# A change to a kernel

A Trainium2 kernel in Tile. Each change is traced through the code before it is run; then its result is given, and at the end why.

## The inputs

From the reference program:

~~~python
D_MODEL = 1024
BATCH = 1
SEQ = 1024
DEPTH = 1
DEC_BATCH = 1
DEC_SEQ = 64
PAST_LEN = 1024
CHUNK = 64
EPS = 1e-6
N_BRANCH = 3
POOL_WINDOWS = (2, 4, 8, 16)
POOL_GROUPS = 4
POOL_GW = D_MODEL // 8
D_A = POOL_GROUPS * POOL_GW
POOL_HIST = 16 - 1
SGU_LEN = 128
SGU_GROUPS = 4
D_B = D_MODEL // 2
SGU_GW = D_B // SGU_GROUPS
GLA_HEADS = 4
GLA_DK = D_MODEL // 2 // GLA_HEADS
GLA_DV = D_MODEL // GLA_HEADS
D_CK = GLA_HEADS * GLA_DK
D_CV = GLA_HEADS * GLA_DV
GLA_RANK = 16
GLA_NORMALIZER = 16.0
GLA_BLOCK = CHUNK // 4
SPLIT_SIZES = (D_A, D_A, D_B, D_B, D_B, D_CK, D_CK, D_CV, D_CV, GLA_RANK, N_BRANCH * D_MODEL)
D_IN = 2 * D_A + 3 * D_B + 2 * D_CK + 2 * D_CV + GLA_RANK + N_BRANCH * D_MODEL
kernel_name = "hybrid_pool_sgu_gla_streaming_step"
_drawn_inputs = setup_inputs
def setup_inputs(seed: int = 0) -> dict:
    key = jax.random.key(seed)
    ks = jax.random.split(key, 26)
    nrm = lambda k, shape, s: jax.random.normal(k, shape, jnp.float32) * s
    D = D_MODEL
    return {
        "x_prompt": nrm(ks[0], (BATCH, SEQ, D), 1.0),
        "x_sample": nrm(ks[1], (DEC_BATCH, DEC_SEQ, D), 1.0),
        "state_pool": nrm(ks[2], (DEPTH, DEC_BATCH, POOL_HIST, D_A), 1.0),
        "state_gla": nrm(ks[3], (DEPTH, DEC_BATCH, GLA_HEADS, GLA_DK, GLA_DV), 1.0),
        "c_prompt": nrm(ks[4], (BATCH, D), 1.0),
        "c_sample": nrm(ks[5], (DEC_BATCH, D), 1.0),
        "ada_w": nrm(ks[6], (DEPTH, D, 3 * D), 0.3 * D ** -0.5),
        "ada_b": nrm(ks[7], (DEPTH, 3 * D), 0.1),
        "pre_norm_g": 1.0 + nrm(ks[8], (DEPTH, D), 0.05),
        "post_norm_g": 1.0 + nrm(ks[9], (DEPTH, D), 0.05),
        "w_in": nrm(ks[10], (DEPTH, D, D_IN), D ** -0.5),
        "pool_w": nrm(ks[11], (DEPTH, POOL_GROUPS, POOL_GW, POOL_GW), POOL_GW ** -0.5),
        "pool_scale": 1.0 + nrm(ks[12], (DEPTH, D_A), 0.1),
        "sgu_norm_g": 1.0 + nrm(ks[13], (DEPTH, D_B), 0.05),
        "sgu_w": nrm(ks[14], (DEPTH, SGU_GROUPS, SGU_LEN, SGU_LEN), SGU_LEN ** -0.5),
        "sgu_b": 1.0 + nrm(ks[15], (DEPTH, SGU_GROUPS, SGU_LEN), 0.1),
        "gla_wa2": nrm(ks[16], (DEPTH, GLA_RANK, D_CK), GLA_RANK ** -0.5),
        "gla_ba": nrm(ks[17], (DEPTH, D_CK), 0.1),
        "gla_norm_g": 1.0 + nrm(ks[18], (DEPTH, GLA_DV), 0.05),
        "w_oa": nrm(ks[19], (DEPTH, D_A, D), D_A ** -0.5),
        "w_ob": nrm(ks[20], (DEPTH, D_B, D), D_B ** -0.5),
        "w_oc": nrm(ks[21], (DEPTH, D_CV, D), D_CV ** -0.5),
        "w_out": nrm(ks[22], (DEPTH, D, D), D ** -0.5),
    }
def setup_inputs(seed=0):
    import zlib
    import numpy as np
    out = dict(_drawn_inputs(seed))
    spreads = {}
    factors = {'state_pool': 5.544,
     'post_norm_g': 5.346,
     'pool_scale': 5.594,
     'sgu_b': 5.31,
     'gla_norm_g': 8.0}
    for name, (base, spread) in spreads.items():
        noise = np.random.default_rng([zlib.crc32(name.encode()), seed]).standard_normal(out[name].shape)
        drawn = base * np.exp(spread * noise) if base else spread * noise
        out[name] = __import__('jax').numpy.asarray(drawn.astype(out[name].dtype))
    for name, factor in factors.items():
        out[name] = (out[name] * factor).astype(out[name].dtype)
    return out
~~~

## The kernel

This version passes the check below. Parts that the changes do not touch are left out, as marked.

~~~python
from collections import deque
from contextlib import ExitStack
from itertools import cycle
import concourse.bass as bass
import concourse.tile as tile
from concourse import mybir
from concourse._compat import with_exitstack
F32 = mybir.dt.float32
F32R = mybir.dt.float32r
BF16 = mybir.dt.bfloat16
U8 = mybir.dt.uint8
AF = mybir.ActivationFunctionType
# ... lines 13 to 15 left out
P = 128
D = 1024
KB = D // P
# ... lines 19 to 21 left out
PC = TH + SH
# ... lines 23 to 28 left out
O_Q, O_K, O_VC, O_GC, O_ZLR, O_GM = 2560, 3072, 3584, 4608, 5632, 5648
UC = 256
# ... lines 31 to 37 left out
ROLES = {
    "q": [0], "k": [1], "bc": [2], "v": [3, 4], "ktok": [5], "qd": [6], "att": [7],
    "X": [8, 9, 11], "osb": [8, 7], "kd": [10], "gc": [10, 5], "s0": [2, 11],
    "vh": [0, 1], "vhlo": [2, 9], "ktoklo": [10], "a": [3], "alo": [4],
}
QUARTERS = (((0, 0),), ((0, 1),), ((1, 0), (1, 1)), (), ((1, 1),), (), ((0, 1),))
PLAIN = ("B11", "B21")
PRODUCTS = ("B11", "T2", "T1", "B21", "T3", "T4", "B22")
H_PLACES = (
# ... lines 47 to 53 left out
class InOrder:
    def __init__(self, tc, eng, cur):
        self._tc, self._eng, self._cur, self._last = tc, eng, cur, None
    def __getattr__(self, name):
        f = getattr(self._eng, name)
        def call(*args, **kw):
            if self._eng not in self._cur["chain"]:
                return f(*args, **kw)
            with self._tc.issue_after(self._last.ins) if self._last else ExitStack():
# ... lines 63 to 66 left out
def tile_hybrid_pool_sgu_gla_step(
    ctx: ExitStack,
# ... lines 69 to 73 left out
    c_prompt,
    c_sample,
# ... lines 76 to 101 left out
):
    nc = tc.nc
    cur = {"chain": (nc.tensor, nc.sync)}
    act, dve, pool, pe, sp = (
        InOrder(tc, e, cur) for e in (nc.scalar, nc.vector, nc.gpsimd, nc.tensor, nc.sync)
    )
    adaw, win, woa, wob, woc, wout = ada_w[0], w_in[0], w_oa[0], w_ob[0], w_oc[0], w_out[0]
# ... lines 109 to 112 left out
    wstack = ExitStack()
    wpool = wstack.enter_context(tc.tile_pool(name="wpool", bufs=1, side="right"))
    hpool = ctx.enter_context(tc.tile_pool(name="hpool", bufs=1))
    psum = ctx.enter_context(tc.tile_pool(name="psum", bufs=1, space=PSUM))
    first = ExitStack()
    c1pool = first.enter_context(tc.tile_pool(name="c1pool", bufs=1))
    serial = [0]
    def nm(base):
        serial[0] += 1
        return f"{base}_{serial[0]}"
    def const(shape, dt, name):
        return cpool.tile(shape, dt, name=name, tag=name, bufs=1)
# ... lines 125 to 128 left out
    def stage(name, dt):
        return bpool.tile([P, BLK], dt, name=nm(name), tag="s", bufs=9)
# ... lines 131 to 138 left out
    def taker(places, make=slot):
        it = iter(places)
        held = []
        def take(name, dt=F32R):
            held.append(next(it))
            return make(held[-1], dt)
        take.held = held
        return take
    def ring(places, make=xslot):
        return taker(cycle(places), make)
    cur["blk"] = ring(range(NX))
    latest = {}
    def behind():
        es = ExitStack()
        for i in latest.values():
            es.enter_context(tc.issue_after(i.ins))
        return es
    def ahead():
        return tc.high_priority(AHEAD) if cur["ahead"] else behind()
# ... lines 158 to 164 left out
    third = psum.tile([P, 2, 512], F32, name="third", tag="third", bufs=1)
    def apsum():
        return psum.tile([P, 512], F32, name=nm("aps"), tag="aps", bufs=2)
    pair_ps = [psum.tile([P, 2, 512], F32, name=f"sps{i}", tag=f"sps{i}", bufs=1) for i in range(2)]
    pair_turn = [0]
    def spsum():
        pair_turn[0] += 1
        return pair_ps[1 - pair_turn[0] % 2]
    def halves(ap):
        return ap.rearrange("p (c n) -> p c n", c=2)
    cf = const([P, NCF], F32, "cf")
    one = cf[:, 0:P]
    recip = cf[:, P : P + 64].rearrange("p (g w) -> p g w", g=4)
    ident = cf[:, P + 64 :]
# ... lines 179 to 188 stand in the diff
    pscale = const([P, 4], F32, "pscale")
    glag = const([P, 2], F32, "glag")
# ... lines 191 to 198 stand in the diff
    ada_col = cols[:, 0:24]
    preg_col = cols[:, 24:32]
    ba_col = cols[:, 42:46]
    def condition():
        ps = apsum()
        c = cols[:, 46:62]
        pe.transpose(ps[:, 0:16], crows, ident[0:16, 0:16])
        dve.tensor_copy(c, ps[:, 0:16])
        act.activation(th_c, c, AF.Tanh, scale=0.5)
        dve.scalar_tensor_tensor(ccv, th_c, 1.0, c, op0=ALU.add, op1=ALU.mult)
# ... lines 209 to 219 stand in the diff
            (rows[36:38, :], gla_norm_g),
            (rows[38:42, :], sgu_norm_g),
            (rows[42:46, :], gla_ba),
        )
    def columns():
        ps = apsum()
        pe.transpose(ps[:, 0:46], rows, ident[0:46, 0:46])
        dve.tensor_copy(cols[:, 0:46], ps[:, 0:46])
        dve.tensor_scalar(pscale, cols[:, 32:36], 0.5, None, op0=ALU.mult)
        dve.tensor_scalar(glag, cols[:, 36:38], 0.5 * P ** -0.5, None, op0=ALU.mult)
    def rstd_of(dst, ss, n, scale, rowsn=P):
        dve.tensor_scalar(dst[:rowsn, :n], ss, scale, EPS, op0=ALU.mult, op1=ALU.add)
        return pool.tensor_tensor(dst[:rowsn, :n], dst[:rowsn, :n], nhalf[:rowsn, :n], op=ALU.pow)
    z_q = [dram([P, 2 * PC], f"z_q{i}") for i in range(4)]
# ... lines 234 to 236 left out
    z_v = [[dram([P, 4, 256], f"z_v{i}_{j}") for j in range(2)] for i in range(4)]
# ... lines 238 to 247 left out
    def put_later(dst, src):
        later.append([LATER, dst, src])
    def dma(dst, src):
        if cur.get("in order"):
            with tc.issue_after(latest[sp].ins) if sp in latest else ExitStack():
                latest[sp] = sp.dma_start(dst, src)
        else:
            sp.dma_start(dst, src)
    def tick(steps=1):
        for e in later:
            e[0] -= steps
        while later and later[0][0] <= 0:
            _, dst, src = later.pop(0)
            dma(dst, src)
    def store(dst, pc, t):
        put_later(dst[:, pc * PC : (pc + 1) * PC], t)
# ... lines 264 to 268 left out
    hx = taker(range(18))
    def x_load(*rows):
        for i in rows:
            m = NS if i == 8 else P
            xt = [hx("x", F32), hx("x", F32)]
            for j in range(2):
                sp.dma_start(xt[j][:m, 0:512], x_src(i)[:, j * 512 : (j + 1) * 512])
            xs.append((xt, m))
    def x_norm(tiles):
        for xt, m in tiles:
            ss = small(2)
            for j in range(2):
                latest[act] = act.activation(
                    scratch()[:m, :], xt[j][:m, 0:512], AF.Square, accum_out=ss[:m, j : j + 1]
                )
            r = small(1)
# ... lines 285 to 291 stand in the diff
        hi, lo = dst
        if hi_eng is act:
            latest[hi_eng] = act.copy(hi, src)
        else:
            latest[hi_eng] = hi_eng.tensor_copy(hi, src)
        latest[lo_eng] = lo_eng.tensor_sub(lo, src, hi.bitcast(F32))
    places = {n: [] for n in PRODUCTS}
    Hb = {n: [None] * 4 for n in PRODUCTS}
    def late(name, dt=F32):
        return const1([P, 512], dt, "late", 4)
    xst = late("xst").rearrange("p (k n) -> p k n", k=KB)
    def x_sample_t():
        xt = xs[0][0]
        ps = apsum()
        for k in range(KB):
            pe.transpose(
                ps[:, k * NS : (k + 1) * NS],
                xt[k // 4][:NS, (k % 4) * P : (k % 4 + 1) * P],
                ident[:NS, :NS],
# ... lines 311 to 318 stand in the diff
                xs[1 + 4 * p + i][0][k // 4][:, (k % 4) * P : (k % 4 + 1) * P],
                ident,
            )
        t = xT[k, p] = slot((42 + 2 * k + p) % NH)[:, 0:TH]
        if k % 2:
# ... lines 324 to 333 stand in the diff
                    act.activation(
                        q[:, 0:TH], xT[k, p], AF.Identity,
                        scale=mod_a[:, k, 0:1], bias=mod_b[:, k, 0:1],
                    )
                else:
                    dve.tensor_scalar(
                        q[:, 0:TH], xT[k, p], mod_a[:, k, 0:1], mod_b[:, k, 0:1],
                        op0=ALU.mult, op1=ALU.add,
                    )
                act.activation(
# ... lines 344 to 352 stand in the diff
        def put(name, src, he, le):
            hl = (alloc(name), alloc(name))
# ... lines 355 to 387 stand in the diff
            w = (slot(10 + 8 * q + k) if q else stage("adaw", F32))[:, 0:512]
            out.append(w)
            sp.dma_start(
                w.rearrange("p (s c) -> p s c", s=2),
                adaw[k * P : (k + 1) * P, 0 : 2 * D].rearrange("p (s c) -> p s c", s=2)[
                    :, :, q * UC : (q + 1) * UC
                ],
            )
        return out
    accs = {}
    def ada_row(q, ks=range(KB)):
# ... lines 399 to 423 stand in the diff
            ma = mod_a[:, ks, s]
            dve.tensor_add(mod_b[:, ks, s], v[:, 0:2, s], ada_col[:, ks])
            dve.scalar_tensor_tensor(
                ma, v[:, 2:4, s], 1.0, ada_col[:, 8 + 2 * q : 10 + 2 * q], op0=ALU.add, op1=ALU.add
            )
            dve.tensor_mul(ma, ma, preg_col[:, ks])
    def ada_gate():
        for j in range(2):
            accs = [const1([P, 512], F32, "late", 4) for _ in range(2)]
            for k in range(KB):
                w = const1([P, 512], F32, "late", 4)
                sp.dma_start(
# ... lines 436 to 438 left out
                for s in range(2):
                    if k == 0:
                        dve.tensor_scalar(
                            accs[s][:, 0:512], w[:, 0:512], cc[:, k, s : s + 1], None, op0=ALU.mult
                        )
                    else:
                        dve.scalar_tensor_tensor(
                            accs[s][:, 0:512],
                            w[:, 0:512],
                            cc[:, k, s : s + 1],
                            accs[s][:, 0:512],
# ... lines 450 to 454 left out
            sp.dma_start(
# ... lines 456 to 459 left out
            sp.dma_start(
                pg[:, 0:512], post_norm_g[0:1, j * 512 : (j + 1) * 512].broadcast_to([P, 512])
            )
            for s in range(2):
                ps = apsum()
                pe.matmul(ps, one, accs[s][:, 0:512], start=True, stop=True)
                g = accs[s]
# ... lines 467 to 470 left out
                sp.dma_start(z_gate[s][j], g[:, 0:512])
                yield 2.0
    def whl(name, tag):
        return wpool.tile(
            [P, 512], F32R, name=nm(name), tag=tag, bufs=NW
        )
    turn = [0]
    def w_split(src, nkk):
        hi = whl("hi", "whi")[:, 0 : nkk * P].rearrange("p (k c) -> p k c", c=P)
        lo = whl("lo", "wlo")[:, 0 : nkk * P].rearrange("p (k c) -> p k c", c=P)
        turn[0] += 1
        with ahead():
            act.copy(hi, src)
            dve.tensor_sub(lo, src, hi.bitcast(F32))
        return hi, lo
    def w_raw(src, c0, nkk):
        v = src.rearrange("(k two p) n -> two p k n", two=2, p=P)
        raw = []
        for j in range(2):
            r = wpool.tile([P, 4, UC], F32, name=nm("raw"), tag="wraw", bufs=NRAW)
# ... lines 491 to 497 stand in the diff
        def A(i, j):
            return raw[j][:, :nkk, i * P : (i + 1) * P]
        def sf(a, b, sub, e):
            t = wpool.tile([P, 4, P], F32, name=nm("sf"), tag="wsf", bufs=3)
            t = t[:, :nkk, :]
# ... lines 503 to 509 stand in the diff
            hi, lo = w
            bh, bl = Bb[name][kk]
            kw = {"skip_group_check": not first}
            for c in range(2):
                o = ps[:, c, 0:CH]
                cs = slice(c * CH, (c + 1) * CH)
                pe.matmul(o, hi[:, kk, :], bh[:, cs], start=(first and kk == 0), stop=False, **kw)
                pe.matmul(o, hi[:, kk, :], bl[:, cs], start=False, stop=False, **kw)
            for c in range(2):
                cs = slice(c * CH, (c + 1) * CH)
                pe.matmul(
                    ps[:, c, 0:CH], lo[:, kk, :], bh[:, cs], start=False, stop=(kk == nkk - 1), **kw
                )
        def product(ps, w, name, first):
            w = w_split(w, nkk)
            for kk in range(nkk):
                step(ps, w, name, kk, first)
        def view(t):
            return halves(t[:, off : off + PC])
        (pA, pB), pC = pair_ps, third
# ... lines 530 to 536 stand in the diff
                feed(kk)
                for ps, w, name in zip((pA, pB, pC), ws, ("B11", "T2", "T1")):
                    step(ps, w, name, kk, True)
            feed(nkk)
            p1 = stage("p1", F32)
            act.copy(view(p1), vA)
            yield nkk
            dve.tensor_add(view(u), view(p1), vB)
            act.copy(vB, view(u))
            act.copy(view(c22), vC)
            yield nkk
            yield nkk
        else:
            product(pA, A(0, 0), "B11", True)
            yield nkk
            yield from finish_unit()
            act.copy(vB, vA)
            product(pB, s2, "T2", False)
            act.copy(view(u), vB)
            yield nkk
            product(pC, s1, "T1", True)
            act.copy(view(c22), vC)
            yield nkk
        def out(i, ps):
            direct = getattr(post, "direct", None)
            if direct:
                direct(i, 0, ps)
            else:
# ... lines 565 to 583 stand in the diff
            yield nkk
        unfinished.append((rest(), blk_now))
    unfinished = []
    def finish_unit():
        while unfinished:
            g, own = unfinished.pop()
            for _ in range(2):
                now, cur["blk"] = cur["blk"], own
                c = next(g)
# ... lines 593 to 596 left out
    cm = const([P, NCM], U8, "cm")
    eye_m = cm[:, 448 : 448 + P]
    up_m = cm[:, 448 + P : 448 + 2 * P]
    def late_consts():
# ... lines 601 to 603 left out
        for i in range(2):
            mt = blk("mask")[:, 0 : NCM // 2]
            ms_ = slice(i * NCM // 2, (i + 1) * NCM // 2)
            sp.dma_start(mt, cst_mask[:, ms_])
            pool.tensor_copy(cm[:, ms_], mt)
        sp.dma_start(plw, pool_w[0].rearrange("g c d -> c g d"))
        sp.dma_start(
# ... lines 611 to 613 left out
        ps = apsum()
        wt = blk("sguw")
        sp.dma_start(
            wt[:, 0:512].rearrange("p (g j) -> p g j", g=4), sgu_w[0].rearrange("g i j -> i g j")
        )
        for g in range(4):
            pe.transpose(ps[:, g * P : (g + 1) * P], wt[:, g * P : (g + 1) * P], ident)
# ... lines 621 to 626 left out
        sp.dma_start(ht[:HIST, 0:512], state_pool[0, 0])
        ps = apsum()
        for g in range(4):
            pe.transpose(
                ps[:, g * HIST : (g + 1) * HIST],
                ht[:HIST, g * P : (g + 1) * P],
                ident[:HIST, :HIST],
            )
        dve.tensor_copy(hist_s, ps[:, 0 : 4 * HIST].rearrange("p (g t) -> p g t", g=4))
    def decay_in():
        wa2 = late("wa2", F32R)[0:96, :]
        w3 = blk("w3")
        for i in range(6):
            sp.dma_start(w3[16 * i : 16 * i + 16, 0:512], gla_wa2[0])
        wz = blk("wz")[:, 0:P].rearrange("p (k n) -> p k n", k=KB)
        sp.dma_start(wz, win[:, O_ZLR : O_ZLR + 16].rearrange("(k p) n -> p k n", p=P))
        yield
        act.copy(wa2, w3[0:96, 0:512])
        dve.tensor_sub(wa2[64:96, :], w3[64:96, 0:512], wa2[64:96, :].bitcast(F32))
        wzs = const1([P, KB, 32], F32R, "once")
        act.copy(wzs[:, :, 0:16], wz)
        dve.tensor_sub(wzs[:, :, 16:32], wz, wzs[:, :, 0:16].bitcast(F32))
        yield wa2, wzs
    def decay(din):
        with behind():
            wa2, wzs = next(din)
        acc = []
        for terms in ((("B11", 0),), (("B21", 1),), (("T1", 0), ("B22", 1))):
            ps = (*pair_ps, third)[len(acc)]
            n = 0
            for name, odd in terms:
                for kk in range(4):
                    for part in Hb[name][kk]:
                        for c in range(2):
                            pe.matmul(
                                ps[0:32, c, 0:CH],
                                wzs[:, 2 * kk + odd, :],
# ... lines 664 to 668 left out
            acc.append(ps[0:32, :, 0:CH])
            if len(acc) == 1:
                d = blk("zd")[0:32, 0:PC]
                act.copy(halves(d), acc[0])
                yield 2.0
        z3 = []
        for p in range(2):
# ... lines 676 to 678 left out
            for q, zq in zip(zz, (z[:, 0:TH], z[:, TH:PC])):
                act.copy(q[0:32, :], zq)
                act.copy(q[64:96, :], zq)
                dve.tensor_sub(q[32:64, :], zq, q[0:32, :].bitcast(F32))
            z3.append(zz)
        yield 7.0
        def soft(items):
            ats = []
            for src, dst, bias in items:
                n = dst.shape[1]
                at = blk("at")[:, 0:n]
                act.activation(at, src, AF.Abs, bias=bias)
                dve.tensor_scalar(dst, src, bias, 0.0, op0=ALU.add, op1=ALU.min)
                ats.append(at)
# ... lines 693 to 697 left out
            for at, (src, dst, bias) in zip(ats, items):
                dve.tensor_sub(dst, dst, at)
        for pair in range(2):
            items, las = [], []
            for head in (2 * pair, 2 * pair + 1):
                for p in range(2):
                    ps = apsum()
# ... lines 705 to 709 left out
                    items.append((ps, la, ba_col[:, head : head + 1]))
                    las.append((head, p, la))
# ... lines 712 to 721 left out
        ps = apsum()
        items = []
        las = blk("las")[:, 0 : 4 * NS]
        for head in range(4):
# ... lines 726 to 734 left out
            items.append((ps[:, hs], las[:, hs], ba_col[:, head : head + 1]))
# ... lines 736 to 744 left out
    def win_unit(c0, post, off=0):
        return s_unit(win, c0, Hb, 4, post, off)
    def keep(dst):
        def post(i, p, t):
            store(dst[i], p, t[:, 0:PC])
        return post
    def post_v(head):
        def post(i, p, t):
            ps = apsum()
            for c in range(4):
                pe.transpose(ps[:, c * P : (c + 1) * P], t[:, c * P : (c + 1) * P], ident)
            vt = blk("vt")
            act.copy(vt[:, 0:512], ps)
            put_later(
                z_v[head][p][:, :, i * P : (i + 1) * P],
                vt[:, 0:512].rearrange("p (c d) -> p c d", c=4),
            )
            ps = apsum()
            pe.transpose(ps[:SH, 0:P], t[:, TH:PC], ident)
            vs = const1([SH, P], F32, "row", 2)
            act.copy(vs, ps[:SH, 0:P])
            put_later(z_vs[head][p * SH : (p + 1) * SH, i * P : (i + 1) * P], vs)
        return post
# ... lines 768 to 771 left out
    def silu2_of(ps):
        th, t = blk("th")[:, 0:PC], stage("t", F32)[:, 0:PC]
        act.activation(halves(th), ps, AF.Tanh, scale=0.5)
        dve.scalar_tensor_tensor(halves(t), halves(th), 1.0, ps, op0=ALU.add, op1=ALU.mult)
        return t
    def silu_post(done):
        def post(i, p, t):
            t = t[:, 0:PC]
            silu2(t)
            done(i, p, t)
        post.direct = lambda i, p, ps: done(i, p, silu2_of(ps))
        return post
    def post_gc(head):
        return silu_post(lambda i, p, t: store(z_gc[2 * head + i], p, t))
    def post_gm(b0):
        def post(i, p, t):
            act.activation(t[:, 0:PC], t[:, 0:PC], AF.Tanh, scale=0.5)
            store(z_gm[b0 + i], p, t[:, 0:PC])
# ... lines 790 to 793 left out
        post.direct = direct
        return post
    st = {}
    def run_sum(e, n, w):
        cur_, step, base = e, 1, 0
        while step < w:
# ... lines 800 to 803 left out
            cur_, base, step = nx, base + step, step * 2
        return cur_
    def hist_out(dst, g, src):
        ps = apsum()
# ... lines 808 to 811 left out
    def post_a(unit):
# ... lines 813 to 817 left out
        def post(i, p, t):
            g = 2 * unit + i
            w = WINDOWS[g]
            es = st.get(("es", g))
            if es is None:
                es = st["es", g] = const1([P, HIST + NS], F32, "es", 2)
                dve.tensor_copy(es[:, 0:HIST], hist_s[:, g, :])
            dve.tensor_copy(
                es[:, HIST + p * SH : HIST + (p + 1) * SH], t[:, HIST + TH : HIST + PC]
            )
            if p == 0:
                dve.memset(t[:, 0:HIST], 0.0)
                tail = st["tail", g] = const1([P, HIST], F32, "tail", 2)
                dve.tensor_copy(tail, t[:, TH : TH + HIST])
            else:
                dve.tensor_copy(t[:, 0:HIST], st.pop(("tail", g)))
                hist_out(new_pool_prompt, g, t[:, TH : TH + HIST])
            s = run_sum(t, HIST + TH, w)
            d = blk("d")
            mean_minus(d[:, 0:TH], s, t, TH, w)
            if p == 0:
                dve.tensor_mul(d[:, 0:16], s[:, HIST : HIST + 16], recip[:, g, :])
                dve.tensor_sub(d[:, 0:16], d[:, 0:16], t[:, HIST : HIST + 16])
            ps = apsum()
            pe.matmul(ps, lc["plw"][:, g, :], d[:, 0:TH], start=True, stop=True)
            yp = st["yp", g, p] = xslot(8 + 2 * i + p)
            act.activation(yp[:, 0:TH], ps, AF.Copy, scale=pscale[:, g : g + 1])
            if p == 1:
                st.pop(("es", g))
                hist_out(new_pool_sample, g, es[:, NS : NS + HIST])
                s = run_sum(es, HIST + NS, w)
                d = blk("ds")
                mean_minus(d[:, 0:NS], s, es, NS, w)
                ps = apsum()
                pe.matmul(ps[:, 0:NS], lc["plw"][:, g, :], d[:, 0:NS], start=True, stop=True)
                for q in range(2):
                    act.activation(
                        st["yp", g, q][:, TH:PC],
                        ps[:, q * SH : (q + 1) * SH],
                        AF.Copy,
                        scale=pscale[:, g : g + 1],
                    )
# ... lines 860 to 867 left out
    def post_vb(unit):
        def post(i, p, t):
            g = 2 * unit + i
            gs = slice(g * P, (g + 1) * P)
            if not vtok:
                vtok.extend(xslot(i)[:, 0:512] for i in range(8))
                vtok.append(late("vtoks")[:NS, :])
            ps = apsum()
            for c in range(4):
                cs = slice(c * P, (c + 1) * P)
                pe.transpose(ps[:, cs], t[:, cs], ident)
            for c in range(4):
                cs = slice(c * P, (c + 1) * P)
                if c % 2:
                    dve.tensor_copy(vtok[4 * p + c][:, gs], ps[:, cs])
                else:
                    act.copy(vtok[4 * p + c][:, gs], ps[:, cs])
            ps = apsum()
            pe.transpose(ps[:SH, 0:P], t[:, TH:PC], ident)
            act.copy(vtok[8][p * SH : (p + 1) * SH, gs], ps[:SH, 0:P])
# ... lines 888 to 905 left out
        ps = apsum()
# ... lines 907 to 952 left out
    def post_u(unit):
        def post(i, p, t):
            st["u", 2 * unit + i, p] = t
# ... lines 956 to 963 left out
    def load(src, c0, n, name, alloc=None):
# ... lines 965 to 1005 left out
    def gla(head, h):
# ... lines 1007 to 1068 left out
        def two(name, src, lo_eng):
            hl = role(name, F32R), role(name + "lo", F32R)
# ... lines 1071 to 1073 left out
        ps = apsum()
# ... lines 1075 to 1121 left out
    def gla_sample():
# ... lines 1123 to 1141 left out
        ps = apsum()
# ... lines 1143 to 1147 left out
        for c in range(4):
            if c % 2 == 0:
                pair = role("s0")
# ... lines 1151 to 1180 left out
        ps = apsum()
# ... lines 1182 to 1203 left out
        ps = apsum()
# ... lines 1205 to 1224 left out
    def pair_in(z, p, alloc, raw_alloc):
        t = load(z, p * PC, PC, "raw", raw_alloc)[:, 0:PC]
        hl = (alloc("hi", F32R), alloc("lo", F32R))
# ... lines 1228 to 1238 left out
    def w_unit(src, c0, nk, alloc=None):
        out = []
        for k0 in range(0, nk, 4):
            r = wpool.tile([P, 4, UC], F32, name=nm("raw"), tag="wraw", bufs=NRAW)
# ... lines 1243 to 1245 left out
            for j in range(2):
                if alloc and (j + k0 // 4) % 2:
                    hi, lo = alloc("hi", F32R)[:, 0:512], alloc("lo", F32R)[:, 0:512]
                else:
                    hi, lo = whl("hi", "whi"), whl("lo", "wlo")
                hi, lo = (x.rearrange("p (k c) -> p k c", c=UC) for x in (hi, lo))
# ... lines 1252 to 1258 left out
    def post_m(br, u):
# ... lines 1260 to 1273 left out
        def post(i, p, t):
            th, m = early.get((i, p)) or fetch(i, p)
            src = t[:, 0:PC]
            t = src if br else place(i, p)
            dve.scalar_tensor_tensor(t, th, 1.0, src, op0=ALU.add, op1=ALU.mult)
            done(i, p, t, m)
# ... lines 1280 to 1286 left out
        post.direct = direct
# ... lines 1288 to 1302 left out
    def pairs_in(z, dst, places_):
        alloc = taker(places_)
# ... lines 1305 to 1346 left out
        (hi, a), (lo, b) = take(F32R), take(F32R)
# ... lines 1348 to 1359 left out
    def m_sums(j):
        spots = []
        (b11, b12), (b21, b22) = (
            [fresh[i, p] if j == 3 else m_load(2 * j + i, p, spots) for p in range(2)]
            for i in range(2)
        )
# ... lines 1366 to 1378 left out
        b11, b12 = (m_load(2 * j, p, spots) for p in range(2))
# ... lines 1380 to 1388 left out
    def wo_split(src):
        turn[0] += 1
        (hi, a), (lo, b) = take(F32R), take(F32R)
        hi, lo = hi[:, 0:512], lo[:, 0:512]
        split(src, (hi, lo), act, pool if turn[0] % 3 == 0 else dve)
        return hi, lo, a, b
    def wo_load(n, kks=range(4)):
        for kk in kks:
            for i, j in QUARTERS[n]:
# ... lines 1398 to 1400 left out
                kept[i, j, kk] = t[:, 0:512], spot
    def wo_in(n):
        out = []
        def op(eng, f, dst, a, b):
            getattr(eng, f)(kept[dst][0], kept[a][0], kept[b][0])
        def drop(name):
            give(kept.pop(name)[1])
        for kk in range(4):
            a00, a01, a10, a11 = ((i, j, kk) for i in range(2) for j in range(2))
            if n == 0:
                out.append(wo_split(kept[a00][0]))
            elif n == 1:
                out.append(wo_split(kept[a01][0]))
                drop(a01)
            elif n == 2:
                op(pool, "tensor_sub", a00, a00, a10)
                op(dve, "tensor_sub", a11, a11, a00)
                out.append(wo_split(kept[a11][0]))
                kept["s2", kk] = kept.pop(a11)
            elif n == 3:
                out.append(wo_split(kept[a00][0]))
                drop(a00)
            elif n == 4:
                kept["A10", kk] = wo_split(kept[a10][0])
                out.append(wo_split(kept[a11][0]))
                op(dve, "tensor_add", a10, a10, a11)
                drop(a11)
            elif n == 5:
                out.append(wo_split(kept[a10][0]))
                drop(a10)
            else:
                op(dve, "tensor_sub", a01, a01, ("s2", kk))
                out.append(wo_split(kept[a01][0]))
                drop(a01)
                drop(("s2", kk))
        return out
    def out_phase(w, sums):
# ... lines 1438 to 1443 left out
        ms = [take(F32R)[0][:, 0:512].rearrange("p (k n) -> p k n", k=4) for _ in range(2)]
        for h in range(2):
            src = msum[0][:, 4 * h : 4 * h + 4, :]
            act.copy(ms[h][:, :, 0:NS], src)
            dve.tensor_sub(ms[h][:, :, NS:], src, ms[h][:, :, 0:NS].bitcast(F32))
        ss = [small(2) for _ in range(9)]
        ob = {}
        def final(i, h, t, eng, n=P):
            act.activation(scratch()[:n, :], t[:n, :], AF.Square, accum_out=ss[i][:n, h : h + 1])
            ob[i, h] = t if eng is pool else take()[0][:, 0:512]
            eng.tensor_mul(ob[i, h][:n, :], t[:n, :], gate[1 if i == 8 else 0, h][:n, 0:512])
            if (i, 1 - h) not in ob:
                return
            pending.append((i, n))
        pending, xr = [], {}
        def x_again(*blocks):
            for i in blocks:
                n = NS if i == 8 else P
                xr[i] = [take() for _ in range(2)]
                for j in range(2):
                    dma(xr[i][j][0][:n, 0:512], x_src(i)[:, j * 512 : (j + 1) * 512])
        def finish():
            if not pending:
                return
            i, n = pending.pop()
# ... lines 1469 to 1481 left out
        def tail(ps, w, odd, first, last):
            for kk in range(4):
                k = 2 * kk + odd
                for x in w[kk][:2]:
                    with tc.issue_after(latest[pe].ins):
                        pe.matmul(
                            ps, ms[k // 4][:, k % 4, :], x,
                            start=(first and kk == 0 and x is w[kk][0]),
                            stop=(last and kk == 3 and x is w[kk][1]),
                        )
        def tail_out(h, ps):
            t = take()[0][:, 0:512]
            act.copy(t[:NS, :], ps[NS : 2 * NS, :])
            dve.tensor_add(t[:NS, :], t[:NS, :], ps[:NS, :])
            final(8, h, t, pool, NS)
        held, part = [], {}
        tps = {}
        for n, name in enumerate(("B11", "B21", "T2", "T3", "T4", "T1", "B22")):
            if n < 6:
                nxt = wo_in(n + 1)
            if n == 0:
                wo_load(2, range(2))
                next(sums[3])
                wo_load(2, range(2, 4))
            elif n < 5:
                wo_load(n + 2)
            if 1 < n < 6:
                for g in sums:
                    next(g)
            if n == 3:
                x_again(0, 1, 2, 3)
            elif n == 4:
                x_again(8)
            elif n == 5:
                x_again(4, 5, 6, 7)
            for i in range(4):
                if n == 0 and i % 2 == 0:
                    held.append(spsum())
                if n == 5 and i == 2:
                    more = spsum()
                if n == 1 or n > 4 and i < 2:
                    ps = third[:, i % 2, :]
                else:
                    ps = (held[i // 2] if n < 5 else more)[:, i % 2, :]
                onto = n in (2, 3, 4, 6)
                cs = slice(i * P, (i + 1) * P)
                for kk in range(4):
                    mh, ml = (x[:, cs] for x in Mb[name, kk][:2])
                    wh, wl = w[kk][:2]
                    kw = {"skip_group_check": onto}
                    pe.matmul(ps, mh, wh, start=(kk == 0 and not onto), stop=False, **kw)
                    pe.matmul(ps, mh, wl, start=False, stop=False, **kw)
                    latest[pe] = pe.matmul(ps, ml, wh, start=False, stop=(kk == 3), **kw)
                if n in (0, 2, 3):
                    part[n, i] = take()[0][:, 0:512]
                    act.copy(part[n, i], ps)
                elif n == 1:
# ... lines 1539 to 1541 left out
                elif n == 4:
                    finish()
                    final(i, 1, ps, dve)
                elif n == 5:
# ... lines 1546 to 1554 left out
            if n in (0, 1):
                if n == 0:
                    tps[0] = apsum()
                tail(tps[0], w, n, n == 0, n == 1)
            if n == 3:
                tps[1] = apsum()
                tail(tps[1], [kept["A10", kk] for kk in range(4)], 0, True, False)
                for kk in range(4):
                    give(*kept["A10", kk][2:])
            if n == 4:
                tail(tps[1], w, 1, False, True)
            for kk in range(4):
                give(*Mb[name, kk][2:], *w[kk][2:])
# ... lines 1568 to 1571 left out
            elif n == 4:
                finish()
                tail_out(1, tps[1])
            elif n == 5:
                finish()
        finish()
    def run(*gens):
        for g in gens:
            for _ in g:
                tick()
# ... lines 1582 to 1584 left out
    def weave(main, side, ratio):
        credit = 0.0
        for c in main:
            tick()
            credit += c * ratio
            while credit > 0:
                try:
                    credit -= next(side)
                    tick()
                except StopIteration:
                    credit = -1e9
        run(side)
    def entered(g):
        for _ in range(3):
            next(g)
            tick()
# ... lines 1601 to 1616 stand in the diff
        x_norm(xs[1:5])
        for k in range(KB):
# ... lines 1619 to 1646 stand in the diff
        next(low)
        weave(
            chain(win_unit(O_K, keep(z_k[0:2])), win_unit(O_Q + 256, keep(z_q[2:4]))),
            low,
            1.0,
        )
        late_consts()
        run(win_unit(O_K + 256, keep(z_k[2:4])))
# ... lines 1655 to 1659 left out
        cur["blk"] = stage
        run(vs[0], gcs[0])
# ... lines 1662 to 1667 left out
        for u in range(2):
            run(
                win_unit(O_A + u * 256, post_a(u), off=HIST),
# ... lines 1671 to 1674 left out
        weave(
            entered(
                chain(
                    *(
                        win_unit(o + u * 256, post(u))
                        for u in range(2)
                        for o, post in ((O_U, post_u), (O_GB, post_gb))
# ... lines 1682 to 1687 left out
        run(win_unit(O_VB, post_vb(0)), win_unit(O_VB + 256, post_vb(1)))
# ... lines 1689 to 1691 left out
        def last_units():
            for g in gm[3:]:
                for i, c in enumerate(g):
                    yield c
                    if i % 2 == 0:
                        next(gate_steps, None)
# ... lines 1698 to 1704 left out
        run(gate_steps)
        tick(LATER)
    def in_order():
        out = [i for n in PRODUCTS for i in places[n]]
        for n in PRODUCTS:
            places[n].clear()
# ... lines 1711 to 1717 left out
    Ab, Bb, Cb = operand(), operand(), operand()
    run(blocks_in(z_ya, Ab, ((0, free[0:14]), (1, free[14:28]))))
    a_free = in_order()
    def units(w, blocks, nkk, br, us=range(4)):
        for u in us:
            yield from s_unit(
                w, u * UC, blocks, nkk, post_m(br, u), feed=None if u or not br else fed
# ... lines 1725 to 1743 left out
    msum.append(slot(idle.pop())[:, 0:512].rearrange("p (k n) -> p k n", k=KB))
    def fed(j):
        if j == 0:
            run(last)
    run(units(woc, Cb, 4, 2, range(3)), finish_unit())
# ... lines 1749 to 1753 left out
    steps = (
        lambda: (wo_load(0), w.extend(wo_in(0))), lambda: m_plain(0), lambda: m_plain(1),
        lambda: next(sums[0]), lambda: next(sums[1]), lambda: next(sums[2]), lambda: None,
    )
    whole = chain(units(woc, Cb, 4, 2, (3,)), finish_unit())
    for n, step in zip(("B11", "T2", "T1", "B21", "T3", "T4", "B22"), zip(whole, steps)):
        give(*((slot, i) for i in places[n]))
        step[1]()
        tick()
    tick(LATER)
    cur["blk"] = stage
# ... lines 1765 to 1770 left out
    run(out_phase(w, sums))
    tick(LATER)
_INS = [
    "x_prompt", "x_sample", "state_pool", "state_gla", "c_prompt", "c_sample", "ada_w", "ada_b",
# ... lines 1775 to 1798 left out
def kernel(**inputs):
# ... lines 1800 to 1811 left out
    for name, a in given:
        arrays[f"in_{name}_dram"] = a
        args.append(
# ... lines 1815 to 1818 left out
    for i, shape in enumerate(_OUTS):
        args.append(
# ... lines 1821 to 1826 left out
~~~

## The check

Each version is built for the chip and then run in the instruction-level simulator with its race detector on. The run must end, and the outputs must be finite and agree with the reference within bounds. A version can fail by a data race, a semaphore race, a deadlock, NaN or inf, wrong values, a read of memory that it has not written, or a refusal by the build. The simulator fills memory that was never written with NaN and refuses most reads of bytes that still belong to an earlier tile. Tile gives a tile its slot at its first write; tiles of one tag take their slots in the order in which the code first writes them, while other ready work may be reordered; a deadlock over slots is found when the kernel is built.

## Change 1, to the kernel above

~~~diff
--- before.py
+++ after.py
@@ -179,10 +179,10 @@
     crows = blk("crows")[:16, 0:P]
     rows = blk("rows")[:46, 0:P]
     cols = const([P, 62], F32, "cols")
-    def rows_in(*pairs):
+    def rows_in(eng, *pairs):
         for dst, src in pairs:
-            sp.dma_start(dst, src.rearrange("o (r c) -> (o r) c", c=P))
-    rows_in((crows[0:8, :], c_prompt), (crows[8:16, :], c_sample))
+            eng.dma_start(dst, src.rearrange("o (r c) -> (o r) c", c=P))
+    rows_in(sp, (crows[0:8, :], c_prompt), (crows[8:16, :], c_sample))
     sp.dma_start(cf, cst_f32)
     nhalf = const([P, 8], F32, "nhalf")
     dve.memset(nhalf, -0.5)
@@ -191,8 +191,6 @@
     th_c = const([P, 16], F32, "th_c")
     ccv = const([P, 16], F32, "ccv")
     cc = const([P, KB, 4], F32, "cc")
-    ccs = const([P, KB, 4], F32R, "ccs")
-    pair = const([4, 2], F32, "pair")
     pool.memset(cc, 0.0)
     mod_a = const([P, KB, 2], F32, "mod_a")
     mod_b = const([P, KB, 2], F32, "mod_b")
@@ -209,11 +207,9 @@
         dve.tensor_scalar(
             cc[:, :, 0:2], ccv.rearrange("p (s k) -> p k s", s=2), 0.5, None, op0=ALU.mult
         )
-        dve.tensor_copy(ccs[:, :, 0:2], cc[:, :, 0:2])
-        dve.tensor_sub(ccs[:, :, 2:4], cc[:, :, 0:2], ccs[:, :, 0:2].bitcast(F32))
-        dve.tensor_add(pair, ident[0:4, 0:2], ident[0:4, 2:4])
     def columns_in():
         rows_in(
+            act,
             (rows[0:24, :], ada_b),
             (rows[24:32, :], pre_norm_g),
             (rows[32:36, :], pool_scale),
@@ -285,7 +281,7 @@
             dve.tensor_add(r[:m, 0:1], ss[:m, 0:1], ss[:m, 1:2])
             latest[pool] = rstd_of(r, r[:m, 0:1], 1, 1.0 / D, m)
             for j in range(2):
-                (pool if j and len(tiles) == 1 else dve).tensor_scalar(
+                dve.tensor_scalar(
                     xt[j][:m, 0:512], xt[j][:m, 0:512], r[:m, 0:1], None, op0=ALU.mult
                 )
     def split(src, dst, hi_eng, lo_eng):
@@ -311,8 +307,9 @@
             )
         act.copy(xst, ps.rearrange("p (k n) -> p k n", k=KB))
     xT = {}
+    banks = cycle([t[:, i, :] for i in range(2) for t in (*pair_ps, third)])
     def x_transpose(k, p):
-        ps = apsum() if k % 4 == 3 else spsum()[:, 0, :]
+        ps = next(banks)
         for i in range(4):
             pe.transpose(
                 ps[:, i * P : (i + 1) * P],
@@ -324,10 +321,15 @@
             latest[dve] = dve.tensor_copy(t, ps)
         else:
             latest[act] = act.copy(t, ps)
+    bt = {}
+    def hput(name, j, src, alloc):
+        hl = (alloc(name), alloc(name))
+        split(src, hl, act, dve)
+        Hb[name][j] = hl
+        places[name] += alloc.held[-2:]
     def x_blocks(j):
         t = []
         for k in (2 * j, 2 * j + 1):
-            tt = []
             for p in range(2):
                 q = blk("t")[:, 0:PC]
                 if k % 2 and p:
@@ -344,9 +346,30 @@
                     q[:, TH:PC], xst[:, k, p * SH : (p + 1) * SH], AF.Identity,
                     scale=mod_a[:, k, 1:2], bias=mod_b[:, k, 1:2],
                 )
-                tt.append(q)
-            t.append(tt)
-        strassen_b(Hb, j, t[0], t[1], taker(H_PLACES[j]))
+                t.append(q)
+        alloc = taker(H_PLACES[j])
+        bt[j] = t, alloc
+        for name, q in (("B11", t[0]), ("B21", t[2]), ("B22", t[3])):
+            hput(name, j, q, alloc)
+    def x_sums(*js):
+        t2 = {}
+        for j in js:
+            (b11, b12, b21, b22), alloc = bt[j]
+            dve.tensor_sub(b11, b12, b11)
+            t2[j] = stage("T", F32)[:, 0:PC]
+            dve.tensor_sub(t2[j], b22, b11)
+            hput("T2", j, t2[j], alloc)
+        for j in js:
+            (b11, b12, b21, b22), alloc = bt[j]
+            hput("T1", j, b11, alloc)
+        for j in js:
+            (b11, b12, b21, b22), alloc = bt[j]
+            dve.tensor_sub(b12, b22, b12)
+            hput("T3", j, b12, alloc)
+        for j in js:
+            (b11, b12, b21, b22), alloc = bt.pop(j)
+            dve.tensor_sub(b21, b21, t2[j])
+            hput("T4", j, b21, alloc)
     def strassen_b(dst, j, b1, b2, alloc):
         b11, b12 = b1
         b21, b22 = b2
@@ -355,33 +378,18 @@
             split(src, hl, he, le)
             dst[name][j] = hl
             places[name] += alloc.held[-2:]
-        if dst is not Hb:
-            t2 = stage("T", F32)[:, 0:PC]
-            put("B11", b11, act, dve)
-            dve.tensor_sub(b11, b12, b11)
-            dve.tensor_sub(t2, b22, b11)
-            put("T2", t2, act, dve)
-            put("T1", b11, act, dve)
-            put("B21", b21, act, dve)
-            pool.tensor_sub(b12, b22, b12)
-            put("T3", b12, act, dve)
-            pool.tensor_sub(b21, b21, t2)
-            put("T4", b21, act, dve)
-            put("B22", b22, act, dve)
-            return
-        t1, t2, t3, t4 = (stage("T", F32)[:, 0:PC] for _ in range(4))
+        t2 = stage("T", F32)[:, 0:PC]
         put("B11", b11, act, dve)
-        dve.tensor_sub(t1, b12, b11)
-        dve.tensor_sub(t2, b22, t1)
+        dve.tensor_sub(b11, b12, b11)
+        dve.tensor_sub(t2, b22, b11)
         put("T2", t2, act, dve)
-        put("T1", t1, act, dve if j == 3 else pool)
-        with behind() if j == 3 else ExitStack():
-            put("B21", b21, act, dve)
-            pool.tensor_sub(t3, b22, b12)
-            put("T3", t3, act, dve)
-            pool.tensor_sub(t4, b21, t2)
-            put("T4", t4, act, dve)
-            put("B22", b22, act, pool)
+        put("T1", b11, act, dve)
+        put("B21", b21, act, dve)
+        pool.tensor_sub(b12, b22, b12)
+        put("T3", b12, act, dve)
+        pool.tensor_sub(b21, b21, t2)
+        put("T4", b21, act, dve)
+        put("B22", b22, act, dve)
     def ada_load(q):
         out = []
         for k in range(KB):
@@ -399,25 +407,16 @@
         if q not in accs:
             accs[q] = apsum()
         for k in ks:
-            w = aw[q][k]
-            if q:
-                pe.matmul(accs[q][0:4, :], cc[:, k, :], w, start=(k == 0), stop=(k == KB - 1))
-                continue
-            hi, lo = whl("ahi", "whi"), whl("alo", "wlo")
-            act.copy(hi, w)
-            dve.tensor_sub(lo, w, hi.bitcast(F32))
-            pe.matmul(accs[q][0:4, :], ccs[:, k, :], hi, start=(k == 0), stop=False)
-            pe.matmul(accs[q][0:4, :], ccs[:, k, :], lo, start=False, stop=(k == KB - 1))
+            pe.matmul(
+                accs[q][0:4, :], cc[:, k, :], aw[q][k], start=(k == 0), stop=(k == KB - 1)
+            )
     def ada_shift_scale(q):
         m = late("modrow")[0:4, :]
         act.copy(m, accs[q][0:4, :])
         pst = accs[q]
         for b in range(4):
             o, mb = pst[:, 2 * b : 2 * b + 2], m[:, b * P : (b + 1) * P]
-            if q:
-                latest[pe] = pe.transpose(o, mb[0:2, :], ident[0:2, 0:2])
-            else:
-                latest[pe] = pe.matmul(o, mb, pair, start=True, stop=True)
+            latest[pe] = pe.transpose(o, mb[0:2, :], ident[0:2, 0:2])
         v = pst[:, 0:8].rearrange("p (b s) -> p b s", s=2)
         ks = slice(2 * q, 2 * q + 2)
         for s in range(2):
@@ -491,7 +490,7 @@
             sp.dma_start(r[:, :nkk, :], v[j][:, :, c0 : c0 + UC])
             raw.append(r)
         return raw
-    def s_unit(src, c0, Bb, nkk, post, off=0, raw=None, feed=None):
+    def s_unit(src, c0, Bb, nkk, post, off=0, raw=None, feed=None, begin=None):
         if raw is None:
             with ahead():
                 raw = w_raw(src, c0, nkk)
@@ -503,7 +502,7 @@
             with ahead():
                 (e.tensor_sub if sub else e.tensor_add)(t, a, b)
             return t
-        late_e = dve if src is woc else pool
+        late_e = dve if begin or src is woc else pool
         s1 = sf(A(1, 0), A(1, 1), False, dve)
         s2 = sf(s1, A(0, 0), True, dve)
         def step(ps, w, name, kk, first):
@@ -530,7 +529,26 @@
         vA, vB, vC = (x[:, :, 0:CH] for x in (pA, pB, pC))
         u, c22 = stage("u", F32), stage("c22", F32)
         blk_now = cur["blk"]
-        if feed:
+        if begin:
+            ws = [w_split(w, nkk) for w in (A(0, 0), A(0, 1), sf(A(0, 1), s2, True, dve))]
+            for kk in range(nkk):
+                begin(kk)
+                for ps, w, name in zip((pB, pA, pC), ws, ("B11", "B21", "B22")):
+                    step(ps, w, name, kk, True)
+            begin(nkk)
+            c11 = stage("c11", F32)
+            act.copy(view(c11), vB)
+            yield nkk
+            product(pB, s2, "T2", False)
+            dve.tensor_add(view(c11), view(c11), vA)
+            post(0, 0, c11)
+            act.copy(view(u), vB)
+            yield nkk
+            product(pA, s1, "T1", True)
+            act.copy(view(c22), vA)
+            dve.tensor_add(u, u, c22)
+            yield nkk
+        elif feed:
             assert not unfinished
             ws = [w_split(w, nkk) for w in (A(0, 0), s2, s1)]
             for kk in range(nkk):
@@ -565,19 +583,21 @@
                 t = stage("c", F32)
                 act.copy(view(t), ps)
                 post(i, 0, t)
-        product(pA, A(0, 1), "B21", False)
-        out(0, vA)
-        yield nkk
+        if not begin:
+            product(pA, A(0, 1), "B21", False)
+            out(0, vA)
+            yield nkk
         s3 = sf(A(0, 0), A(1, 0), True, late_e)
         product(pB, s3, "T3", False)
         dve.tensor_add(view(c22), view(c22), vB)
         yield nkk
-        s4 = sf(A(0, 1), s2, True, late_e)
+        s4 = None if begin else sf(A(0, 1), s2, True, late_e)
         def rest():
             product(pB, A(1, 1), "T4", False)
             out(1, vB)
             yield nkk
-            product(pC, s4, "B22", False)
+            if not begin:
+                product(pC, s4, "B22", False)
             dve.tensor_add(view(u), view(u), vC)
             post(0, 1, u)
             post(1, 1, c22)
@@ -1601,16 +1621,14 @@
         return g
     with first:
         cur["ahead"] = False
+        columns_in()
         condition()
         x_load(8, 0, 1, 2, 3, 4, 5, 6, 7)
         aw = [ada_load(0)]
-        columns_in()
-        aw += [ada_load(1)]
         raw = w_raw(win, O_Q, 4)
-        aw += [ada_load(2)]
+        aw += [ada_load(q) for q in range(1, 4)]
         din = decay_in()
         next(din)
-        aw += [ada_load(3)]
         cur["blk"] = ring([*range(4, 12), 0, 1])
         x_norm(xs[0:1])
         x_sample_t()
@@ -1619,28 +1637,34 @@
             x_transpose(k, 0)
             if k % 2:
                 x_norm(xs[5 + k // 2 : 6 + k // 2])
+        columns()
         for k in range(KB):
+            x_transpose(k, 1)
             ada_row(0, [k])
-            x_transpose(k, 1)
-        columns()
-        for j in range(3):
-            n = 2 if j else 0
-            ada_row(j + 1, range(n))
-            ada_shift_scale(j)
-            ada_row(j + 1, range(n, KB))
-            if j < 2:
-                x_blocks(j)
-        def feed(j):
-            if j == 0:
+        def rows_of(q):
+            ada_row(q, range(2))
+            ada_shift_scale(q - 1)
+            ada_row(q, range(2, KB))
+        rows_of(1)
+        x_blocks(0)
+        rows_of(2)
+        def begin(j):
+            if j == 1:
+                x_sums(0)
+                x_blocks(1)
+                rows_of(3)
+            elif j == 2:
+                ada_shift_scale(3)
                 x_blocks(2)
-                ada_shift_scale(3)
-            if j == 2:
+                x_sums(1)
+            elif j == 3:
                 x_blocks(3)
+            elif j == 4:
+                x_sums(2, 3)
                 cur["blk"] = ring([10, 11, *range(10)])
-            if j == 4:
                 cur["chain"] = ()
                 cur["ahead"] = True
-        run(s_unit(win, O_Q, Hb, 4, keep(z_q[0:2]), raw=raw, feed=feed))
+        run(s_unit(win, O_Q, Hb, 4, keep(z_q[0:2]), raw=raw, begin=begin))
         low = decay(din)
         next(low)
         run(finish_unit())
~~~

### Trace

1. The hunks in order.
- `rows_in` takes an engine; the condition rows stay on `sp`, the 46 column rows move to `act`.
- `ccs` and `pair` are removed, with their writers in `condition`.
- `x_norm` scales only on `dve`.
- `x_transpose` takes its bank from `banks`, six banks over `pair_ps` and `third`.
- `x_blocks` keeps four tiles per j in `bt` and splits B11, B21, B22. `x_sums` makes T2, T1, T3, T4. `strassen_b` loses its Hb branch.
- `ada_row` uses plain F32 for every q; `ada_shift_scale` always transposes.
- `s_unit` gains `begin`, with new tiles and new bank roles.
- The driver is reordered around `rows_of` and `begin(j)`.

2. Row loads on `act`. `columns_in()` now runs before `condition()`. ScalarE may issue HWDGE DMAs and these are plain copies without a cast. The destination `rows` is read in `columns()` by `pe.transpose(ps[:, 0:46], rows, ...)`. Tile tracks that tile's accesses, so the wait is placed across engines.

3. Removed names. Is `ccs` or `pair` still read? Their printed readers outside `condition` were the q == 0 branches of `ada_row` and `ada_shift_scale`, both gone. `cc[:, :, 0:2]` is still written in `condition`, and columns 2:4 are zeroed by `pool.memset(cc, 0.0)`. The product `accs[q][0:4, :]` has rows 0 and 1 meaningful, and `mb[0:2, :]` transposed with `ident[0:2, 0:2]` yields them. This closes.

4. The `banks` cycle. The comprehension gives sps0/0, sps1/0, third/0, sps0/1, sps1/1, third/1. Sixteen transposes wrap it. Trip 0 writes sps0/0 and trip 6 writes it again after a copy by `act` or `dve` into `xT`. These are slices of persistent tiles, so the write waits for the earlier copy. Each output is 512 F32, exactly 2 KiB. It closes.

5. `aps` has two buffers. `accs[0]` is written during the second transpose loop, after `columns()` used its own. `rows_of(1)` writes `accs[1]` and then reads and transposes into `accs[0]`. `rows_of(2)` writes `accs[2]`, which waits for the last use of `accs[0]`, a use already issued. `rows_of(3)` does the same against `accs[1]`. No cycle on this tag.

6. Modulation order. `x_blocks(0)` needs k = 0, 1, from `ada_shift_scale(0)` in `rows_of(1)`. `x_blocks(1)` needs shift 1, done in `rows_of(2)`. `x_blocks(2)` needs shift 2, done in `rows_of(3)` at j = 1. `x_blocks(3)` needs shift 3, done at j = 2. All precede their reads.

7. The ring of ten places for `q`: j = 0 takes 4..7, j = 1 takes 8..11, j = 2 takes 0, 1, 4, 5, j = 3 takes 6, 7, 8, 9. Places 4 and 5 are re-taken at `begin(2)`, after `x_sums(0)` ran at `begin(1)`. Places 8 and 9 are re-taken at `begin(3)`, after `x_sums(1)` at the end of `begin(2)`. So no live block is overwritten in code order. `H_PLACES` is left out, so the order in which its slots come free cannot be checked.

8. Values in `x_sums`. `b11` becomes T1 = B12 - B11 after B11 was split; t2 = B22 - T1; `b12` becomes B22 - B12 for T3; `b21` becomes B21 - T2 for T4. They match the removed formulas. First use: `step(... kk ...)` for B11, B21, B22 at kk follows `begin(kk)`, with block 0 made before the unit and blocks 1, 2, 3 made at j = 1, 2, 3. The T products run after `begin(4)`, which calls `x_sums(2, 3)`. It closes.

9. Algebra of the begin branch. pB = A00·B11 = P1, pA = A01·B21 = P2, pC = (A01 - s2)·B22 = P3. c11 = P1 is copied, then T2 goes onto pB, giving P1 + s2·T2 = U2. c11 += P2 is C11. u = U2. pA is restarted with s1·T1 = P5, c22 = P5, u = U2 + P5. Later pB gains s3·T3, c22 adds it (C22), T4 makes C21, and u += vC gives C12. The values in the columns in use are right. Accumulation onto pB keeps the bits set by P1's first matmul, since each `c` half is a bank of its own and only pA restarts. `wsf` with three buffers holds s1, s2 and s4'. s3 reuses the slot of one of them that its split has freed. It closes.

10. Widths in the same branch. `act.copy(view(u), vB)` and `act.copy(view(c22), vA)` write through `t[:, off : off + PC]`. The unit is `s_unit(win, O_Q, Hb, 4, ..., begin=begin)`, so off = 0. PC = TH + SH: `vtok` takes four 128-wide blocks and a 32-wide rest per half, so TH = 512, SH = 32 and PC = 544. The written columns are 0..543.
The next line is `dve.tensor_add(u, u, c22)`, without `view`. It reads the whole tile, [P, BLK]. Is BLK larger than 544? Its definition is left out, but `stage` makes all such tiles, and `win_unit(O_A + u * 256, post_a(u), off=HIST)` runs the same `view` on `u` and `c22` with off = 15, ending at column 559. `post_a` also slices to `HIST + PC`. So BLK is at least 559, and columns 544..558 at least are read in both operands.

11. Does anything write those columns before? `u, c22 = stage("u", F32), stage("c22", F32)` has only the two viewed copies as writers before the add. Former holders of tag "s" were `adaw` on columns 0:512 and `T` on 0:PC, so even an earlier owner never filled them, and their data would not belong to `u` anyway. The read is of bytes never written in this tile, on every schedule. Two other adds in the function, `dve.tensor_add(view(c22), view(c22), vB)` and `dve.tensor_add(view(c11), view(c11), vA)`, stay in the view.

12. Would the stray columns matter in an output? `keep` stores `t[:, 0:PC]`, so any NaN there would not reach z_q. The final values would be right, and the failure is at the read itself.

13. Weighing. The orders and algebra visible in the text hold; slot order in `H_PLACES` is open. The whole-tile add on `u` and `c22` is certain on any schedule and comes in the first unit. The forecast is a refused read of unwritten or foreign bytes at that `tensor_add`.

Verdict before the run: it reads memory that it has not written, or goes out of bounds (chance of passing: 5 in 100).

### Result

The version read memory that it had not written, or went out of bounds.

~~~text
RuntimeError: Attempt to read data for sbuf tensor u_132_605 (id: 142) accessed memory that's partially uninitialized
~~~

## Trying a fix

Step 10 found this fault: tensor `u_132_605` is the `stage("u", F32)` tile of the begin branch, and `dve.tensor_add(u, u, c22)` reads it past `view`, where only the two viewed copies wrote. The repair must keep both operands in the view, as the neighbouring adds do.

~~~diff
--- before.py
+++ after.py
@@ -547,5 +547,5 @@
             product(pA, s1, "T1", True)
             act.copy(view(c22), vA)
-            dve.tensor_add(u, u, c22)
+            dve.tensor_add(view(u), view(u), view(c22))
             yield nkk
         elif feed:
~~~

With `view` on all three operands the add touches only the 544 columns that the two copies wrote, and `post` later reads `t[:, 0:PC]`, the same columns. No tile or slot is added. The remaining risk is a fault that the stopped run hid: the left-out `H_PLACES` order against the new split order, or the nine `stage` slots. The algebra of the branch holds, so a pass is likelier than not. Chance of passing: 80 in 100.

The patched version passed the check.

The run confirms that the whole-tile add was the fault and that no other one stopped the check behind it; the patched version was not run on a chip. The patch cures the fault, since no unwritten column is read at that line any more. It adds no order and gives up no part of the change. The printed lines of the branch show no second place to mend.

## Why change 1 failed

The rule comes from the stated check: with most reads, this add's among them, an instruction may read only bytes that have been written in the tile it reads, even where the result's extra columns are never stored. The adds into `u` that were there before the change, `dve.tensor_add(view(u), view(p1), vB)` in the feed branch and `dve.tensor_add(view(u), view(u), vC)` in `rest`, both stay inside the view.

By the code, a chip would compute the same stored values. The add is elementwise, and `keep` stores only `t[:, 0:PC]`, so stray values in columns from 544 reach no output.

The trace in hindsight. Steps 10 and 11 decided it: the add without `view`, and no writer for the columns past 543. Step 12 also holds: `keep` cuts at PC. Step 10 infers a lower bound for BLK, whose definition is left out, from `off=HIST`; the message bears out that the tile is wider than the view. Step 7 left the slots of `H_PLACES` open; the patched version leaves them and the bank cycle of step 4 as they were, so the check accepts both, and the algebra of step 9 with them.

To carry over. When a new branch fills tiles through a narrowing view, check that every later read of those tiles stays within the columns written by then, since one whole-tile input reads columns that nobody wrote.
